# A change to a kernel

A Trainium2 kernel in raw Bass. Each change is traced through the code before it is run; then its result is given, and at the end why.

## The inputs

From the reference program:

~~~python
D_MODEL = 1024
BATCH = 1
SEQ = 1024
DEPTH = 1
DEC_BATCH = 8
DEC_SEQ = 1
PAST_LEN = 1024
PAGE_SIZE = 128
CHUNK = 128
A_GROUPS = 8
A_GROUP_DIM = 64
A_WIDTH = A_GROUPS * A_GROUP_DIM
HEAD_DIM = 64
HEADS_PER_GROUP = 4
DILATION_GROUPS = ((128, 1), (512, 4), (2048, 16))
N_DGROUPS = len(DILATION_GROUPS)
B_QK_WIDTH = N_DGROUPS * HEADS_PER_GROUP * HEAD_DIM
B_OUT_WIDTH = HEADS_PER_GROUP * HEAD_DIM
ROPE_THETA = 10000.0
IN_SPLITS = (A_WIDTH, 2 * A_WIDTH, 2 * A_WIDTH + B_QK_WIDTH, 2 * A_WIDTH + 2 * B_QK_WIDTH,
             2 * A_WIDTH + 3 * B_QK_WIDTH, 2 * A_WIDTH + 3 * B_QK_WIDTH + D_MODEL)
IN_WIDTH = 2 * A_WIDTH + 3 * B_QK_WIDTH + 2 * D_MODEL
N_EXPERT_GROUPS = 4
EXPERTS_PER_GROUP = 8
N_EXPERTS = N_EXPERT_GROUPS * EXPERTS_PER_GROUP
TOP_K = 2
D_EXPERT = 512
MOE_BLOCK = 128
EPS = 1e-6
kernel_name = 'gated_gmlp_dilated_swa_hiermoe_step'
~~~

The reference program's inputs, by name, type and shape:

~~~text
x_prompt: float32 [1, 1024, 1024]
x_sample: float32 [8, 1, 1024]
cache_kv_g0: float32 [1, 8, 128, 2, 4, 64]
cache_kv_g1: float32 [1, 8, 512, 2, 4, 64]
cache_kv_g2: float32 [1, 8, 1024, 2, 4, 64]
norm1_g: float32 [1, 1024]
w_in: float32 [1, 1024, 5376]
b_in: float32 [1, 5376]
a_ln_g: float32 [1, 512]
a_ln_b: float32 [1, 512]
w_spatial: float32 [1, 8, 128, 128]
b_spatial: float32 [1, 8, 128]
w_a_proj: float32 [1, 512, 1024]
w_b_proj: float32 [1, 256, 1024]
w_o: float32 [1, 1024, 1024]
norm2_g: float32 [1, 1024]
w_group_router: float32 [1, 1024, 4]
b_group_router: float32 [1, 4]
w_expert_router: float32 [1, 1024, 32]
b_expert_router: float32 [1, 32]
w_gate: float32 [1, 32, 1024, 512]
w_up: float32 [1, 32, 1024, 512]
w_down: float32 [1, 32, 512, 1024]
final_norm_g: float32 [1024]
~~~

## The kernel

This version passes the check below. Parts that the changes do not touch are left out, as marked.

~~~python
from contextlib import ExitStack, contextmanager
import numpy as np
import concourse.bass as bass
from concourse import mybir
from concourse.alu_op_type import AluOpType as ALU
ACT = mybir.ActivationFunctionType
F32 = mybir.dt.float32
F32R = mybir.dt.float32r
I32 = mybir.dt.int32
X = mybir.AxisListType.X
P = 128
D = 1024
KD = D // P
SEQ = 1024
NS = 8
TOK = SEQ + NS
NT = SEQ // P
TILES = NT + 1
PAST = 1024
# ... lines 20 to 30 left out
NEG = -1.0e30
NE = 32
# ... lines 33 to 40 stand in the diff
AR = HW + 2 * H
COL_U, COL_VA, COL_Q, COL_K, COL_V = 0, AW, 2 * AW, 2 * AW + NG * HW, 2 * AW + 2 * NG * HW
# ... lines 43 to 55 left out
TC = 344
# ... lines 57 to 102 left out
def build(nc, a, out):
    ctx = ExitStack()
    with ctx:
# ... lines 106 to 109 left out
        def sem_b(name):
            return ctx.enter_context(nc.semaphore(name))
# ... lines 112 to 119 left out
        h2_d = scratch("moe_input", (TOK, D))
        ys_d = scratch("expert_rows", (2 * TOK, D))
        base = (nc.sbuf_base + 63) // 64 * 64
        top = nc.sbuf_usable_end
        class Region:
            def __init__(self, at, end=top):
                self.at, self.end = at, end
            def __call__(self, name, shape, dt=F32):
                size = int(np.prod(shape[1:])) * 4
                t = nc.alloc_sbuf_tensor_at(name, shape, dt, offset=self.at)
                self.at += (size + 31) // 32 * 32
                assert self.at <= self.end, (name, self.at, self.end)
                return t
        keep = Region(base)
# ... lines 134 to 141 stand in the diff
        ss = keep("square_sums", [P, TILES])
        rstd = keep("rstd", [P, TILES])
        hh_at = keep.at
# ... lines 145 to 147 left out
        raw_at = r0.at
# ... lines 149 to 151 left out
        r1_at = r0.at
        psum = ctx.enter_context(nc.psum_tensor("psum", [P, 8, 512], F32))
        def bank(i):
            return psum[:, i, :]
        def chain_of(eng, s):
            n = [0]
            def link(ins):
                n[0] += 1
                ins.then_inc(s, 1)
                eng.wait_ge(s, n[0])
# ... lines 162 to 264 left out
        with nc.Block() as block:
# ... lines 266 to 378 left out
            def _(act):
                def h_hi(t):
                    r = rows(t)
                    act.wait_ge(s_hT, t + 1)
                    for half in range(2):
                        src = bank(3 + 2 * (t % 2) + half).rearrange("p (k q) -> p k q", k=4)[:, :, 0:r]
# ... lines 385 to 401 left out
                def split_hi(c):
                    act.wait_ge(s_w[c % 2], 16 * (c // 2 + 1))
                    if c >= 2:
                        act.wait_ge(s_pj, FIRST_STEP[c - 1])
                    nc.scalar.activation(wh[:, c % 2].rearrange("p k n -> p (k n)"),
                                         raw[:, c % 2].rearrange("p k n -> p (k n)"),
                                         ACT.Copy).then_inc(s_wh, 1)
# ... lines 409 to 462 left out
                def split_lo(c):
                    dve.wait_ge(s_wh, c + 1)
                    nc.vector.tensor_tensor(wl[:, c % 2].rearrange("p k n -> p (k n)"),
                                            raw[:, c % 2].rearrange("p k n -> p (k n)"),
                                            wh[:, c % 2].rearrange("p k n -> p (k n)").bitcast(F32),
                                            ALU.subtract).then_inc(s_wl, 1)
# ... lines 469 to 839 left out
        with nc.Block() as block:
# ... lines 841 to 935 left out
            def _(act):
# ... lines 937 to 989 left out
                for s, (u, n, j) in enumerate(GS):
# ... lines 991 to 995 left out
                    x_ = gl[u % 2][:, n, j * TC:(j + 1) * TC]
# ... lines 997 to 999 left out
            def _(dve):
# ... lines 1001 to 1017 left out
                for t in range(TILES):
                    r = rows(t)
                    cols = slice(t * P, t * P + r)
# ... lines 1021 to 1063 left out
                def combine(t):
# ... lines 1065 to 1104 left out
                    else:
                        link(red)
                        vs = new[:].rearrange("p (g w) c -> p g w c", g=NG)
                        for g in range(NG):
# ... lines 1109 to 1111 left out
                            add = nc.vector.tensor_tensor(ocm[0:NS, :], ocm[0:NS, :], vs[:, g, 2, :], ALU.add)
# ... lines 1113 to 1115 left out
                for t in range(TILES + 1):
# ... lines 1117 to 1128 left out
                    if t:
                        r = rows(t - 1)
                        cols = slice((t - 1) * P, (t - 1) * P + r)
# ... lines 1132 to 1145 left out
                for s, (u, n, j) in enumerate(GS):
# ... lines 1147 to 1151 left out
                    x_ = gl[u % 2][:, n, j * TC:(j + 1) * TC]
# ... lines 1153 to 1164 left out
            def _(pe):
# ... lines 1166 to 1222 left out
                for s, (u, n, j) in enumerate(GS):
# ... lines 1224 to 1231 left out
                    xh, xl = (sah, sal) if u % 2 == 0 else (oh_, ol_)
# ... lines 1233 to 1249 left out
        xo = r5w("x_rows", [P, 2, D])
        jk5 = r5w("square_junk2", [P, D])
        g2row = r5w("norm2_row", [P, D])
# ... lines 1253 to 1260 stand in the diff
        ramp = rc("ramps", [P, 4 + NE + 2 * NBMAX + 1 + P])
        valid = rc("valid", [P, TILES])
        num = rc("assignment_numbers", [P, 2, 2 * TILES])
        gmx = rc("group_max", [P, TILES])
        v12 = rc("top_values", [P, 2, TILES])
# ... lines 1266 to 1273 stand in the diff
        rw = Region(wraw_at, wraw_at + 2 * 2048 * 4)
        oh = rw("chosen_onehots", [P, 2, TILES, NE])
        msk = rw("chosen", [P, TILES, NE])
        msum = rw("chosen_so_far", [P, TILES, NE])
        ohp = rw("place_onehot", [P, 2, TILES, P])
        w4 = rw("group_match", [P, 4])
        pen = rw("group_penalty", [P, 4])
        em = rw("expert_logits", [P, NE])
        wmt = rw("weighted_match", [P, NE])
# ... lines 1283 to 1307 stand in the diff
        s_mth = sem_b("merged_hi_ready")
        s_mtl = sem_b("merged_lo_ready")
        s_wop = sem_b("w_o_products")
# ... lines 1311 to 1330 left out
        s_tm = sem_b("slot_table_products")
# ... lines 1332 to 1353 stand in the diff
        BY_DVE = [t for t in ORDER if t not in BY_PE]
# ... lines 1355 to 1359 left out
        s_sw = sem_b("silu_table_loaded")
# ... lines 1361 to 1363 left out
        r8 = Region(hh_at, r1_at)
        y1 = r8("first_rows", [P, TILES, D])
# ... lines 1366 to 1372 stand in the diff
        def summed(t):
# ... lines 1374 to 1387 left out
        s_gf = sem_b("final_gain_in")
# ... lines 1389 to 1411 stand in the diff
        def expert_of(eng, b):
            if isinstance(b, int) and b == 0:
                return 0
            return eng.value_load(blk[0:1, 0, bass.ds(b, 1)], min_val=0, max_val=NE - 1)
        @contextmanager
        def if_fresh(eng, b):
            if isinstance(b, int) and b == 0:
                yield
            else:
# ... lines 1421 to 1437 stand in the diff
            @block.sync
            def _(sp):
# ... lines 1440 to 1454 left out
                sp.dma_start(cbef[:], a["c_before"]).then_inc(s_fc, 16)
                sp.dma_start(cone[:], a["c_ones"]).then_inc(s_fc, 16)
                sp.dma_start(ramp[:], a["c_ramp"].partition_broadcast(P)).then_inc(s_fc, 16)
                sp.dma_start(valid[:], a["c_valid"]).then_inc(s_fc, 16)
                sp.dma_start(num[:], a["c_number"].rearrange("p c k t -> p c (k t)")).then_inc(s_fc, 16)
                for t in range(TILES):
                    r = rows(t)
# ... lines 1462 to 1495 stand in the diff
                for t in ORDER:
                    r = rows(t)
                    sp.dma_start(y1[0:r, t, :], ys_d[t * P:t * P + r]).then_inc(s_fi[t], 16)
                    sp.dma_start(y2[0:r, t, :], ys_d[TOK + t * P:TOK + t * P + r]).then_inc(s_fi[t], 16)
                for i, t in enumerate(ORDER):
                    sp.wait_ge(s_fo, i + 1)
                    sp.dma_start(y_rows[t], y2[0:rows(t), t, :]).then_inc(s_out, 16)
# ... lines 1503 to 1552 stand in the diff
                def tile_hi(t):
                    r = rows(t)
                    if t >= 2:
                        act.wait_ge(s_wop, t - 1)
                    nc.scalar.copy(mth[:, t % 2, :, 0:r], mrg[:, :, token_cols(t)]).then_inc(s_mth, 1)
# ... lines 1558 to 1575 left out
                for t in range(TILES):
# ... lines 1577 to 1581 left out
                    else:
# ... lines 1583 to 1645 stand in the diff
                for i, t in enumerate(ORDER):
# ... lines 1647 to 1659 left out
            def _(dve):
                link = chain_of(dve, s_c5)
                def tile_lo(t):
                    r = rows(t)
                    dve.wait_ge(s_mth, t + 1)
                    nc.vector.tensor_tensor(mtl[:, t % 2, :, 0:r], mrg[:, :, token_cols(t)],
                                            mth[:, t % 2, :, 0:r].bitcast(F32), ALU.subtract).then_inc(s_mtl, 1)
                def add_rows(t):
                    r = rows(t)
                    dve.wait_ge(s_wop, t + 1)
# ... lines 1670 to 1673 left out
                    for half in range(2):
                        cols = slice(512 * half, 512 * half + 512)
                        nc.vector.tensor_tensor(x2[0:r, t % 2, cols], bank(2 * (t % 2) + half)[0:r, :],
                                                xo[0:r, t % 2, cols], ALU.add).then_inc(s_x2, 1)
# ... lines 1678 to 1688 left out
                def choose(t):
# ... lines 1690 to 1713 left out
                    V.tensor_tensor(msk[0:r, t, :], oh[0:r, 0, t, :], oh[0:r, 1, t, :], ALU.add).then_inc(s_mk, 1)
                    dve.wait_ge(s_mk, 2 * t + 1)
                    if t:
                        V.tensor_tensor(msum[:, t, :], msum[:, t - 1, :], msk[:, t, :], ALU.add).then_inc(s_mk, 1)
# ... lines 1718 to 1720 left out
                def place(t):
                    r = rows(t)
                    dve.wait_ge(s_rn, t + 1)
                    V.tensor_tensor(trk[0:r], oh[0:r, :, t, :],
                                    rank_bank(t)[0:r, 0:NE].unsqueeze(1).to_broadcast([r, 2, NE]),
# ... lines 1726 to 1739 stand in the diff
                link(V.memset(msk[:, NT, :], 0.0))
# ... lines 1741 to 1745 left out
                for t in range(TILES):
                    if t + 1 < TILES:
                        tile_lo(t + 1)
                    if t == 0:
                        dve.wait_ge(s_rc, 16 * 6)
                        V.tensor_tensor(wr[:], wr[:], g2col[:].unsqueeze(2).to_broadcast([P, KD, 36]),
                                        ALU.mult).then_inc(s_wr, 1)
# ... lines 1753 to 1761 left out
                        place(t - 2)
# ... lines 1763 to 1770 stand in the diff
                dve.wait_ge(s_fe, 1)
# ... lines 1772 to 1779 left out
                V.tensor_tensor(cmpo[:], ramp[0:NE, RB:RB + NBMAX], bank(1)[0:NE, 64:65].to_broadcast([NE, NBMAX]),
# ... lines 1781 to 1811 stand in the diff
                    link(V.tensor_scalar(owner, bank(7)[0:1, 0:NBMAX], float(NE - 1), None, ALU.min))
                    link(V.memset(fresh[:, 0:1], 1.0))
# ... lines 1814 to 1819 stand in the diff
                    link(V.tensor_reduce(pg[:], ge[:], X, ALU.add))
                    link(V.reciprocal(pg[:], pg[:]))
                    dve.wait_ge(s_vx, 1)
                    link(V.tensor_scalar(wmx[:], v12[:, 1], 1.0, None, ALU.add))
                    link(V.reciprocal(wmx[:], wmx[:]))
# ... lines 1825 to 1865 stand in the diff
                        t = ORDER[i]
# ... lines 1867 to 1869 left out
                        nc.vector.scalar_tensor_tensor(y1[0:r, t, :], y1[0:r, t, :], gate2[0:r, t, 0:1],
                                                       x_row(t), ALU.mult, ALU.add).then_inc(s_f1, 1)
                        dve.wait_ge(s_f1, n + 1)
                        nc.vector.scalar_tensor_tensor(y1[0:r, t, :], y2[0:r, t, :], gate2[0:r, t, 1:2],
                                                       y1[0:r, t, :], ALU.mult, ALU.add).then_inc(s_f2, 1)
                    if i:
# ... lines 1876 to 1880 left out
                        nc.vector.scalar_tensor_tensor(y2[0:r, t, :], summed(t), rstd[0:r, t:t + 1],
                                                       gfr[0:r, :], ALU.mult, ALU.mult).then_inc(s_fo, 1)
            @block.tensor
            def _(pe):
# ... lines 1885 to 1926 left out
                for t in range(TILES):
# ... lines 1928 to 1936 left out
                    products(t, 1, range(KD)).then_inc(s_wop, 1)
# ... lines 1938 to 1963 left out
                pe.wait_ge(s_cmo, 1)
# ... lines 1965 to 2038 stand in the diff
                    pe.wait_ge(s_fx[t], 16)
# ... lines 2040 to 2042 left out
                    for half in range(2):
                        cols = slice(512 * half, 512 * half + 512)
# ... lines 2045 to 2055 left out
def _constants():
# ... lines 2057 to 2065 left out
    for g, d in enumerate((1, 4, NT)):
        order = tokens.reshape(SEQ // d, d).T.reshape(-1)
        pos = np.concatenate([order, np.full(P, PAST)]).astype(f)
# ... lines 2069 to 2095 left out
~~~

## The check

Each version is built for the chip and then run in the instruction-level simulator with its race detector on. The run must end, and the outputs must be finite and agree with the reference within bounds. A version can fail by a data race, a semaphore race, a deadlock, NaN or inf, wrong values, a read of memory that it has not written, or a refusal by the build. The simulator fills memory that was never written with NaN and refuses most reads of bytes that still belong to an earlier tile.

## Change 1, to the kernel above

~~~diff
--- before.py
+++ after.py
@@ -33,8 +33,10 @@
 NEG_GROUPS = 4
 PER_GROUP = 8
 DE = 512
-BLK = 128
+BLK = 64
 NBMAX = NE + 2 * TOK // BLK
+NR = TOK // BLK + 1
+HD = D // 2
 NONE = 1 << 12
 assert NONE > 2 * TOK
 CW = 256
@@ -134,8 +136,6 @@
         ident = keep("ident", [P, P])
         logits = keep("logits", [P, TILES, 36])
         gate2 = keep("gate2", [P, TILES, 2])
-        blk = keep("block_table", [1, 2, NBMAX], I32)
-        nblk = keep("n_blocks", [1, 2], I32)
         bcol = keep("bias_columns", [P, ZW // P])
         eps = keep("epsilon", [P, 1])
         mv = keep("va_moments", [P, TILES, 2])
@@ -1253,8 +1253,10 @@
         UN = 6
         rc_at = (top - 3328) // 64 * 64
         wraw_at = rc_at - UN * 2048 * 4
-        wraw = nc.alloc_sbuf_tensor_at("expert_raw", [P, UN, 2048], F32, offset=wraw_at)
         assert r5.at <= wraw_at
+        SET0 = (wraw_at - raw_at) // 4
+        assert UN * 2048 <= SET0
+        wraw = nc.alloc_sbuf_tensor_at("expert_raw", [P, SET0 + UN * 2048], F32, offset=raw_at)
         rc = Region(rc_at)
         cbef = rc("before", [P, P])
         cone = rc("ones", [P, P])
@@ -1266,8 +1268,10 @@
         ge = rc("group_exp", [P, TILES, 4])
         pg = rc("group_prob", [P, TILES])
         wmx = rc("value_sum", [P, TILES])
-        cmpo = rc("owner_compare", [NE, NBMAX])
-        btf = rc("block_table_float", [1, 2, NBMAX])
+        odd_ = rc("block_is_odd", [1, NBMAX // 2])
+        hcol = rc("half_offset", [P, 1])
+        pairs_ = rc("n_pairs", [1, 1])
+        assert rc.at <= top
         R4, R32, RB, R128 = 0, 4, 4 + NE, 4 + NE + NBMAX
         RP = R128 + NBMAX + 1
         NA = 2 * TILES
@@ -1283,25 +1287,30 @@
         wm1 = rw("match_max", [P, 1])
         trk = rw("rank_terms", [P, 2, NE])
         rk = rw("rank", [P, 2])
-        cm9 = rw("rank_compare", [P, 2, TILES])
+        cm9 = rw("rank_compare", [P, 2, NR])
         cnt = rw("blocks_in_expert", [P, 2, TILES])
         pos = rw("place", [P, 2])
-        cm32 = rw("total_compare", [NE, TILES])
+        cm32 = rw("total_compare", [NE, NR])
         nbc = rw("expert_blocks", [NE, 1])
         nbb = rw("expert_blocks_wide", [NE, P])
         bsum = rw("block_number", [P, 2, TILES])
         rh = Region(r1_at + 4 * 8192, r1_at + 5 * 8192)
         tfb = rh("first_block_terms", [P, TILES, NE])
         ohb = rh("block_onehot", [P, 2, TILES, NBMAX])
+        cmpo = rh("owner_compare", [NE, NBMAX])
+        btf = rh("block_table_float", [1, 3, NBMAX])
         s_fc = sem_b("routing_consts_in")
         s_ui = [sem_b(f"expert_half_in{u}") for u in range(UN)]
         SLOT = [2, 3, 4, 5, 0, 1]
+        USED = (0, 2, 1, 3, 4, 5)
+        def raw_half(base, u):
+            return wraw[:, base + 2048 * SLOT[u]:base + 2048 * SLOT[u] + 2048]
         gate_v = a["w_gate"][0].rearrange("e (u k p) n -> e u p k n", u=2, p=P)
         up_v = a["w_up"][0].rearrange("e (u k p) n -> e u p k n", u=2, p=P)
         down_v = a["w_down"][0].rearrange("e (u k p) n -> e u p k n", u=2, p=P)
-        def load_half(sp, u, e):
+        def load_half(sp, u, e, odd):
             src = (gate_v, up_v, down_v)[u // 2]
-            sp.dma_start(wraw[:, SLOT[u]].rearrange("p (k n) -> p k n", k=(2 if u >= 4 else 4)),
+            sp.dma_start(raw_half(0 if odd else SET0, u).rearrange("p (k n) -> p k n", k=(2 if u >= 4 else 4)),
                          src[bass.ds(e, 1), u % 2].rearrange("o p k n -> (o p) k n")).then_inc(s_ui[u], 16)
         s_rc = sem_b("router_consts_in")
         s_xi = [sem_b(f"x_rows_in{i}") for i in range(2)]
@@ -1332,22 +1341,21 @@
         s_cmo = sem_b("owner_compare_ready")
         s_own = sem_b("owners_counted")
         ra = Region(hh_at, raw_at)
-        weh = ra("expert_hi", [P, UN, 2048], F32R)
-        rows_at = ra.at
-        xTh = ra("block_T_hi", [P, KD, P], F32R)
-        xTl = ra("block_T_lo", [P, KD, P], F32R)
-        sil = ra("silu_gate", [P, DE])
-        hid = ra("hidden", [P, DE])
-        hTh = ra("hidden_T_hi", [P, 4, P], F32R)
-        hTl = ra("hidden_T_lo", [P, 4, P], F32R)
-        wel = Region(raw_at, r1_at)("expert_lo", [P, UN, 2048], F32R)
+        wx = ra("expert_weights", [P, UN, 2048])
+        xT = ra("block_T", [P, KD, P])
+        sil = ra("silu_gate", [BLK, DE])
+        hid = ra("hidden", [BLK, DE])
+        hT = ra("hidden_T", [P, 4, BLK])
+        yb = ra("block_out", [P, HD])
         r7 = Region(r1_at, wraw_at)
-        xg = r7("block_rows", [P, 2, D])
-        yb = r7("block_out", [P, D])
+        xg = r7("block_rows", [P, D])
         idx = r7("block_tokens", [P, 1], I32)
         odx = r7("block_out_rows", [P, 1], I32)
-        tab = r7("slot_table", [P, 2 * NBMAX], I32)
+        tab = r7("slot_table", [P, 2 * NBMAX + 4], I32)
         tbf = r7("second_choice", [P, NBMAX])
+        OUT_AT = NBMAX + 4
+        blk = r7("block_table", [1, 3, NBMAX], I32)
+        nblk = r7("n_blocks", [1, 3], I32)
         NPRE = 6
         ORDER = [NT] + list(range(NT))
         BY_PE = [1, 3, 5]
@@ -1366,7 +1374,7 @@
         y2 = r8("second_rows", [P, TILES, D])
         jk8 = r8("square_junk3", [P, D])
         dg = r8("gate_diagonals", [P, len(BY_PE), 2, P])
-        xl = Region(wraw_at + 2 * 2048 * 4)("x_rows_final_rest", [P, TILES - NPRE, D])
+        xl = Region(wraw_at + 2 * 2048 * 4, rc_at)("x_rows_final_rest", [P, TILES - NPRE, D])
         y_rows = [out[0][0, t * P:(t + 1) * P] for t in range(NT)] + [out[1].rearrange("b s d -> (b s) d")]
         def x_row(t):
             return xf[0:rows(t), t, :] if t < NPRE else xl[0:rows(t), t - NPRE, :]
@@ -1389,23 +1397,19 @@
         s_fi = [sem_b(f"expert_rows_in{t}") for t in range(TILES)]
         s_fx = [sem_b(f"x_rows_in_final{t}") for t in range(TILES)]
         s_bt = sem_b("block_table_ready")
-        s_uh = [sem_b(f"{n}_hi_ready") for n in ("gate", "up", "down")]
-        s_ul = [sem_b(f"{n}_lo_ready") for n in ("gate", "up", "down")]
-        s_um = [sem_b(f"{n}_multiplied") for n in ("gate", "up", "down")]
-        s_lh = sem_b("last_down_hi_ready")
-        s_ll = sem_b("last_down_lo_ready")
+        s_uc = [sem_b(f"expert_half_copied{u}") for u in range(UN)]
+        s_gu = sem_b("gate_up_multiplied")
+        s_dn = sem_b("down_multiplied")
         s_tb = sem_b("slot_table_ready")
         s_ix = sem_b("block_tokens_copied")
         s_ox = sem_b("block_out_rows_copied")
         s_xg = sem_b("block_rows_in")
         s_xT = sem_b("block_transposed")
-        s_xh = sem_b("block_T_hi_ready")
-        s_xl = sem_b("block_T_lo_ready")
+        s_xc = [sem_b(f"block_T_copied{i}") for i in range(2)]
         s_si = sem_b("silu_ready")
         s_hd = sem_b("hidden_ready")
         s_hT7 = sem_b("hidden_transposed")
-        s_th = sem_b("hidden_T_hi_ready")
-        s_tl = sem_b("hidden_T_lo_ready")
+        s_hc = sem_b("hidden_T_copied")
         s_xz = sem_b("block_rows_cleared")
         s_y = sem_b("block_out_ready")
         s_yo = sem_b("block_out_stored")
@@ -1421,17 +1425,32 @@
                 with eng.If(eng.value_load(blk[0:1, 1, bass.ds(b, 1)], min_val=0, max_val=1) > 0):
                     yield
         def over_blocks(eng, body):
-            body(0, 0, 0)
+            body(0, 0)
             eng.wait_ge(s_bt, 1)
             n = eng.value_load(nblk[0:1, 0:1], min_val=NE, max_val=NBMAX)
             last2 = eng.value_load(nblk[0:1, 1:2], min_val=NE - 2, max_val=NBMAX - 2)
-            body(1, 0, 1)
+            body(1, 1)
             with eng.Fori(2, NBMAX - 1, 2) as b:
                 with eng.If(b < n):
-                    body(b, b, 0)
+                    body(b, 0)
                     with eng.If(b + 1 < n):
-                        body(b + 1, b, 1)
+                        body(b + 1, 1)
             return last2
+        def raw_base(eng, b):
+            if isinstance(b, int) and b == 0:
+                return SET0
+            return eng.value_load(blk[0:1, 2, bass.ds(b, 1)], min_val=0, max_val=SET0)
+        def copy_half(eng, copy, u, b):
+            with if_fresh(eng, b):
+                e = expert_of(eng, b)
+                base = raw_base(eng, b)
+                eng.wait_ge(s_ui[u], 16 * e + 16)
+                if u < 4 and later(b, 1):
+                    eng.wait_ge(s_gu, 2 * b - 1 + u % 2)
+                if u >= 4 and later(b, 1):
+                    eng.wait_ge(s_dn, 2 * b - 1 + u % 2)
+                src = raw_half(base, u) if isinstance(base, int) else wraw[:, bass.ds(base + 2048 * SLOT[u], 2048)]
+                copy(wx[:, u], src).then_inc(s_uc[u], 1)
         def later(b, d):
             return not isinstance(b, int) or b >= d
         with nc.Block() as block:
@@ -1462,34 +1481,44 @@
                     if t + 2 < TILES:
                         load_tile(t + 2)
                     if t < 4:
-                        load_half(sp, t, 0)
+                        load_half(sp, USED[t], 0, 0)
                     sp.wait_ge(s_x2, 2 * (t + 1))
                     sp.dma_start(x2_d[t * P:t * P + r], x2[0:r, t % 2, :]).then_inc(s_x2o[t % 2], 16)
+                    if t == NT:
+                        for u in USED[:4]:
+                            sp.wait_ge(s_ui[u], 16)
+                            load_half(sp, u, 1, 1)
                     sp.wait_ge(s_h2, t + 1)
                     sp.dma_start(h2_d[t * P:t * P + r], h2[0:r, t % 2, :]).then_inc(s_h2o[t % 2], 16)
                 for i in range(2):
                     sp.wait_ge(s_x2o[i], 16 * len(range(i, TILES, 2)))
                     sp.wait_ge(s_h2o[i], 16 * len(range(i, TILES, 2)))
-                def load(e, halves):
-                    for u in halves:
-                        sp.wait_ge(s_ul[u // 2], 2 * e - 1 + u % 2)
-                        load_half(sp, u, e)
-                load(1, range(1))
-                sp.wait_ge(s_tb, 1)
+                sp.wait_ge(s_tb, 2)
                 sp.wait_ge(s_xg, 16)
-                load(1, range(1, 2))
-                for u in range(4, UN):
-                    load_half(sp, u, 0)
-                load(1, range(2, 4))
-                with sp.Fori(2, NE) as e:
-                    load(e, range(4))
-                    load(e - 1, range(4, UN))
-                load(NE - 1, range(4, UN))
+                for u in USED[4:]:
+                    load_half(sp, u, 0, 0)
+                for u in USED[4:]:
+                    sp.wait_ge(s_ui[u], 16)
+                    load_half(sp, u, 1, 1)
+                copied, landed = sp.alloc_register("awaited_copies"), sp.alloc_register("awaited_bytes")
+                def load(e, odd):
+                    sp.reg_mov(copied, e - 1)
+                    sp.reg_mov(landed, 16 * e)
+                    for u in USED:
+                        sp.wait_ge(s_uc[u], 1)
+                        sp.wait_ge(s_uc[u], copied)
+                        sp.wait_ge(s_ui[u], 32)
+                        sp.wait_ge(s_ui[u], landed)
+                        load_half(sp, u, e, odd)
+                with sp.Fori(2, NE - 1, 2) as e:
+                    load(e, 0)
+                    load(e + 1, 1)
                 sp.wait_ge(s_bt, 1)
                 sp.dma_start(gfr[:], a["final_norm_g"].partition_broadcast(P)).then_inc(s_gf, 16)
                 for t in range(TILES):
                     if t == NPRE:
-                        sp.wait_ge(s_ul[0], 2 * NE)
+                        for u in range(2):
+                            sp.wait_ge(s_uc[u], NE - 1)
                     sp.dma_start(x_row(t), x2_d[t * P:t * P + rows(t)]).then_inc(s_fx[t], 16)
                 last2 = sp.value_load(nblk[0:1, 1:2], min_val=NE - 2, max_val=NBMAX - 2)
                 sp.wait_ge(s_yo, 16 * last2 + 32)
@@ -1503,50 +1532,49 @@
                 sp.wait_ge(s_out, 16 * TILES)
             @block.gpsimd
             def _(pool):
-                for buf in (1, 0):
-                    pool.wait_ge(s_wop, TILES - buf)
-                    pool.memset(xg[:, buf], 0.0).then_inc(s_xz, 1)
-                pool.wait_ge(s_xz, 2)
+                pool.wait_ge(s_wop, TILES)
+                pool.memset(xg[:], 0.0).then_inc(s_xz, 1)
+                pool.wait_ge(s_xz, 1)
                 for i in range(2):
                     pool.wait_ge(s_h2o[i], 16 * len(range(i, TILES, 2)))
-                pool.wait_ge(s_tb, 1)
+                pool.wait_ge(s_tb, 2)
                 count = pool.alloc_register("awaited_count")
-                def gather(b, buf):
-                    if later(b, 2):
-                        pool.wait_ge(s_xT, b - 1)
-                    if later(b, 1):
-                        pool.wait_ge(s_xg, 16 * b)
-                    if later(b, 2):
-                        nc.gpsimd.tensor_copy(idx[:], tab[:, bass.ds(b, 1)]).then_inc(s_ix, 1)
-                        pool.reg_mov(count, b - 1)
-                        pool.wait_ge(s_ix, 1)
-                        pool.wait_ge(s_ix, count)
-                    pool.indirect_dma_start(xg[:, buf], None, h2_d[:, :],
-                                            bass.IndirectOffsetOnAxis(ap=idx[:] if later(b, 2) else tab[:, b:b + 1],
-                                                                      axis=0),
+                ys_halves = ys_d[:, :].rearrange("r (h c) -> (r h) c", h=2)
+                def fetch(ap):
+                    pool.indirect_dma_start(xg[:], None, h2_d[:, :], bass.IndirectOffsetOnAxis(ap=ap, axis=0),
                                             bounds_check=TOK - 1, oob_is_err=False).then_inc(s_xg, 16)
+                def gather(b):
+                    pool.reg_mov(count, b + 3)
+                    pool.wait_ge(s_xT, 4)
+                    pool.wait_ge(s_xT, count)
+                    nc.gpsimd.tensor_copy(idx[:], tab[:, bass.ds(b + 3, 1)]).then_inc(s_ix, 2)
+                    pool.reg_mov(count, b + 1)
+                    pool.wait_ge(s_ix, 2)
+                    pool.wait_ge(s_ix, count)
+                    fetch(idx[:])
                 def scatter(b):
                     if later(b, 1):
                         pool.wait_ge(s_yo, 16 * b)
-                    nc.gpsimd.tensor_copy(odx[:], tab[:, bass.ds(b + NBMAX, 1)]).then_inc(s_ox, 1)
+                    nc.gpsimd.tensor_copy(odx[:], tab[:, bass.ds(b + OUT_AT, 1)]).then_inc(s_ox, 1)
                     pool.reg_mov(count, b + 1)
                     pool.wait_ge(s_ox, 1)
                     pool.wait_ge(s_ox, count)
-                    pool.reg_mov(count, 2 * b + 2)
-                    pool.wait_ge(s_ox, 1)
                     pool.wait_ge(s_y, count)
-                    pool.indirect_dma_start(ys_d[:, :], bass.IndirectOffsetOnAxis(ap=odx[:], axis=0),
-                                            yb[:], None, bounds_check=2 * TOK - 1,
+                    pool.indirect_dma_start(ys_halves, bass.IndirectOffsetOnAxis(ap=odx[:], axis=0),
+                                            yb[:], None, bounds_check=4 * TOK - 1,
                                             oob_is_err=False).then_inc(s_yo, 16)
-                def body(b, even, odd):
-                    gather(b + 1, 1 - odd)
-                    if later(b, 2):
-                        scatter(b - 2)
-                gather(0, 0)
+                def body(b, odd):
+                    if odd:
+                        gather(b)
+                    if later(b, 1):
+                        scatter(b - 1)
+                fetch(tab[:, 0:1])
+                pool.wait_ge(s_xT, 2)
+                fetch(tab[:, 2:3])
                 last2 = over_blocks(pool, body)
-                scatter(last2)
                 scatter(last2 + 1)
-                pool.wait_ge(s_xg, 16 * last2 + 48)
+                pairs = pool.value_load(nblk[0:1, 2:3], min_val=NE // 2, max_val=NBMAX // 2)
+                pool.wait_ge(s_xg, 16 * pairs + 32)
                 pool.wait_ge(s_yo, 16 * last2 + 32)
             @block.scalar
             def _(act):
@@ -1583,63 +1611,41 @@
                         copy_T(t)
                         root(t)
                 act.wait_ge(s_wop, TILES)
-                def split_hi(m, b):
-                    with if_fresh(act, b):
-                        e = expert_of(act, b)
-                        for u in (2 * m, 2 * m + 1):
-                            act.wait_ge(s_ui[u], 16 * e + 16)
-                            if later(b, 1):
-                                act.wait_ge(s_um[m], 2 * b - 1 + u % 2)
-                            nc.scalar.copy(weh[:, u], wraw[:, SLOT[u]]).then_inc(s_uh[m], 1)
-                split_hi(0, 0)
-                split_hi(1, 0)
+                copy_half(act, nc.scalar.copy, 0, 0)
+                copy_half(act, nc.scalar.copy, 1, 0)
                 act.wait_ge(s_ge, 1)
                 nc.scalar.activation(ge[:], ge[:], ACT.Exp).then_inc(s_gx, 1)
                 act.wait_ge(s_vd, 1)
                 nc.scalar.activation(v12[:, 1], v12[:, 1], ACT.Exp).then_inc(s_vx, 1)
                 act.wait_ge(s_vx, 1)
-                nc.scalar.activation(sil[:, 0:1], v12[:, 1, 0:1], ACT.Silu).then_inc(s_sw, 1)
+                nc.scalar.activation(sil[:, 0:1], v12[0:BLK, 1, 0:1], ACT.Silu).then_inc(s_sw, 1)
                 act.wait_ge(s_sw, 1)
                 def silu(b):
-                    act.wait_ge(s_um[0], 2 * b + 2)
+                    act.wait_ge(s_gu, 2 * b + 2)
                     if later(b, 1):
                         act.wait_ge(s_hd, b)
-                    nc.scalar.activation(sil[:], bank(0), ACT.Silu).then_inc(s_si, 1)
-                def rows_hi(b):
+                    nc.scalar.activation(sil[:], psum[BLK:P, 0, :], ACT.Silu).then_inc(s_si, 1)
+                def rows_copied(b):
                     act.wait_ge(s_xT, b + 1)
-                    for half in range(2):
-                        nc.scalar.copy(xTh[:, 4 * half:4 * half + 4].rearrange("p k q -> p (k q)"),
-                                       bank(2 + half)).then_inc(s_xh, 1)
-                def hidden_hi(b):
+                    nc.scalar.copy(xT[:, 0:4].rearrange("p k q -> p (k q)"), bank(2)).then_inc(s_xc[0], 2)
+                def hidden_copied(b):
                     act.wait_ge(s_hT7, b + 1)
-                    nc.scalar.copy(hTh[:].rearrange("p k q -> p (k q)"), bank(4)).then_inc(s_th, 1)
-                def out_rows(b):
-                    act.wait_ge(s_um[2], 2 * b + 2)
+                    nc.scalar.copy(hT[:].rearrange("p k q -> p (k q)"), bank(4)[:, 0:4 * BLK]).then_inc(s_hc, 1)
+                def body(b, odd):
                     if later(b, 1):
-                        act.wait_ge(s_yo, 16 * b)
-                    for half in range(2):
-                        nc.scalar.copy(yb[:, 512 * half:512 * half + 512], bank(5 + half)).then_inc(s_y, 1)
-                def body(b, even, odd):
+                        copy_half(act, nc.scalar.copy, 0, b)
+                        silu(b - 1)
+                    if not odd:
+                        rows_copied(b)
                     if later(b, 1):
-                        split_hi(0, b)
-                        silu(b - 1)
-                    rows_hi(b)
-                    if later(b, 1):
-                        split_hi(1, b)
-                    if later(b, 2):
-                        out_rows(b - 2)
-                    if later(b, 1):
-                        hidden_hi(b - 1)
-                        split_hi(2, b - 1)
+                        copy_half(act, nc.scalar.copy, 1, b)
+                        hidden_copied(b - 1)
+                        copy_half(act, nc.scalar.copy, 4, b - 1)
                 last2 = over_blocks(act, body)
                 silu(last2 + 1)
-                for u in range(2):
-                    act.wait_ge(s_ui[4 + u], 16 * NE)
-                    nc.scalar.copy(weh[:, u], wraw[:, SLOT[4 + u]]).then_inc(s_lh, 1)
-                act.wait_ge(s_hT7, last2 + 2)
-                nc.scalar.copy(xTh[:, 0:4].rearrange("p k q -> p (k q)"), bank(4)).then_inc(s_th, 1)
-                out_rows(last2)
-                out_rows(last2 + 1)
+                hidden_copied(last2 + 1)
+                copy_half(act, nc.scalar.copy, 4, last2 + 1)
+                act.wait_ge(s_uc[5], NE)
                 for n, t in enumerate(BY_PE):
                     for c in range(2):
                         nc.scalar.mul(dg[:, n, c, :], ident[:], gate2[:, t, c:c + 1]).then_inc(s_dg, 1)
@@ -1726,14 +1732,16 @@
                                     ALU.mult).then_inc(s_rr, 1)
                     dve.wait_ge(s_rr, t + 1)
                     link(V.tensor_reduce(rk[0:r, :], trk[0:r], X, ALU.add))
-                    link(V.tensor_tensor(cm9[0:r], rk[0:r, :].unsqueeze(2).to_broadcast([r, 2, TILES]),
-                                         ramp[0:r, R128:R128 + TILES].unsqueeze(1).to_broadcast([r, 2, TILES]),
+                    link(V.tensor_tensor(cm9[0:r], rk[0:r, :].unsqueeze(2).to_broadcast([r, 2, NR]),
+                                         ramp[0:r, R128:R128 + NR].unsqueeze(1).to_broadcast([r, 2, NR]),
                                          ALU.is_ge))
                     link(V.tensor_reduce(cnt[0:r, :, t], cm9[0:r], X, ALU.add))
                     link(V.scalar_tensor_tensor(pos[0:r, :], cnt[0:r, :, t], -float(BLK), rk[0:r, :],
                                                 ALU.mult, ALU.add))
                     for c in range(2):
-                        link(V.tensor_scalar(ohp[0:r, c, t, :], ramp[0:r, RP:RP + P], pos[0:r, c:c + 1],
+                        link(V.tensor_scalar(ohp[0:r, c, t, :].rearrange("p (two q) -> p two q", two=2),
+                                             ramp[0:r, RP + P - BLK:RP + P].unsqueeze(1).to_broadcast([r, 2, BLK]),
+                                             pos[0:r, c:c + 1],
                                              num[0:r, 1, c * TILES + t:c * TILES + t + 1],
                                              ALU.is_equal, ALU.mult))
                 link(V.memset(oh[:, :, NT, :], 0.0))
@@ -1763,8 +1771,8 @@
                 place(NT - 1)
                 choose(NT)
                 dve.wait_ge(s_tot, 1)
-                link(V.tensor_tensor(cm32[:], ramp[0:NE, R128:R128 + TILES],
-                                     bank(0)[0:NE, 0:1].to_broadcast([NE, TILES]), ALU.is_lt))
+                link(V.tensor_tensor(cm32[:], ramp[0:NE, R128:R128 + NR],
+                                     bank(0)[0:NE, 0:1].to_broadcast([NE, NR]), ALU.is_lt))
                 link(V.tensor_reduce(nbc[:], cm32[:], X, ALU.add))
                 V.tensor_scalar(nbb[:], nbc[:].to_broadcast([NE, P]), 1.0, None, ALU.max).then_inc(s_nb, 1)
                 place(NT)
@@ -1781,31 +1789,18 @@
                                 ALU.is_ge).then_inc(s_cmo, 1)
                 normed(NT)
                 link = chain_of(dve, s_c6)
-                def split_lo(m, b):
-                    with if_fresh(dve, b):
-                        e = expert_of(dve, b)
-                        for u in (2 * m, 2 * m + 1):
-                            dve.wait_ge(s_uh[m], 2 * e + 1 + u % 2)
-                            nc.vector.tensor_tensor(wel[:, u], wraw[:, SLOT[u]], weh[:, u].bitcast(F32),
-                                                    ALU.subtract).then_inc(s_ul[m], 1)
                 def hidden(b):
                     dve.wait_ge(s_si, b + 1)
-                    dve.wait_ge(s_um[1], 2 * b + 2)
                     if later(b, 1):
                         dve.wait_ge(s_hT7, b)
-                    nc.vector.tensor_tensor(hid[:], bank(1), sil[:], ALU.mult).then_inc(s_hd, 1)
-                def rows_lo(b):
-                    for half in range(2):
-                        dve.wait_ge(s_xh, 2 * b + half + 1)
-                        nc.vector.tensor_tensor(
-                            xTl[:, 4 * half:4 * half + 4].rearrange("p k q -> p (k q)"), bank(2 + half),
-                            xTh[:, 4 * half:4 * half + 4].rearrange("p k q -> p (k q)").bitcast(F32),
-                            ALU.subtract).then_inc(s_xl, 1)
-                def hidden_lo(b):
-                    dve.wait_ge(s_th, b + 1)
-                    nc.vector.tensor_tensor(hTl[:].rearrange("p k q -> p (k q)"), bank(4),
-                                            hTh[:].rearrange("p k q -> p (k q)").bitcast(F32),
-                                            ALU.subtract).then_inc(s_tl, 1)
+                    nc.vector.tensor_tensor(hid[:], psum[0:BLK, 0, :], sil[:], ALU.mult).then_inc(s_hd, 1)
+                def rows_copied(b):
+                    dve.wait_ge(s_xT, b + 2)
+                    nc.vector.tensor_copy(xT[:, 4:8].rearrange("p k q -> p (k q)"), bank(3)).then_inc(s_xc[1], 2)
+                def out_rows(b):
+                    dve.wait_ge(s_dn, 2 * b + 2)
+                    dve.wait_ge(s_ox, b + 1)
+                    nc.vector.tensor_copy(yb[:], bank(5)).then_inc(s_y, 1)
                 def block_table():
                     owner, fresh = btf[:, 0, :], btf[:, 1, :]
                     dve.wait_ge(s_own, 1)
@@ -1814,6 +1809,14 @@
                     link(V.tensor_tensor(fresh[:, 1:], owner[:, 1:], owner[:, 0:NBMAX - 1], ALU.not_equal))
                     link(V.tensor_copy(nblk[:, 0:1], bank(7)[0:1, 64:65]))
                     link(V.tensor_scalar(nblk[:, 1:2], bank(7)[0:1, 64:65], -2.0, None, ALU.add))
+                    odds = ramp[0:1, RB:RB + NBMAX].rearrange("p (b two) -> p two b", two=2)[:, 1]
+                    link(V.tensor_tensor(odd_[:], odds, bank(7)[0:1, 64:65].to_broadcast([1, NBMAX // 2]), ALU.is_lt))
+                    link(V.tensor_reduce(pairs_[:], odd_[:], X, ALU.add))
+                    link(V.tensor_copy(nblk[:, 2:3], pairs_[:]))
+                    set_ = btf[:, 2, :]
+                    link(V.tensor_copy(blk[:, 2, :], owner))
+                    link(V.tensor_scalar(blk[:, 2, :], blk[:, 2, :], 1, None, ALU.bitwise_and))
+                    link(V.tensor_scalar(set_, blk[:, 2, :], -float(SET0), float(SET0), ALU.mult, ALU.add))
                     V.tensor_copy(blk[:], btf[:]).then_inc(s_bt, 1)
                 def gates():
                     dve.wait_ge(s_gx, 1)
@@ -1825,41 +1828,42 @@
                     link(V.tensor_tensor(gate2[:, :, 0], pg[:], wmx[:], ALU.mult))
                     link(V.tensor_tensor(gate2[:, :, 1], gate2[:, :, 0], v12[:, 1], ALU.mult))
                 dve.wait_ge(s_h2, TILES)
-                split_lo(0, 0)
+                copy_half(dve, nc.vector.tensor_copy, 2, 0)
                 dve.wait_ge(s_tm, 1)
                 prod = bank(4)[:, 0:NBMAX]
                 link(V.tensor_scalar(tbf[:], prod, float(TOK - NONE), -float(TOK), ALU.is_ge, ALU.mult))
-                V.scalar_tensor_tensor(tab[:, 0:NBMAX], prod, float(NONE), tbf[:], ALU.add, ALU.add).then_inc(s_tb, 1)
-                link(V.tensor_scalar(tab[:, NBMAX:2 * NBMAX], prod, float(NONE), None, ALU.add))
+                link(V.tensor_scalar(tab[:, NBMAX:OUT_AT], prod[:, 0:4], 0.0, float(NONE), ALU.mult, ALU.add))
+                for two in range(2):
+                    half = slice(BLK * two, BLK * two + BLK)
+                    V.scalar_tensor_tensor(
+                        tab[half, 0:NBMAX].rearrange("p (s e) -> p e s", e=2)[:, 0],
+                        prod[half].rearrange("p (s e) -> p e s", e=2)[:, two], float(NONE),
+                        tbf[half].rearrange("p (s e) -> p e s", e=2)[:, two], ALU.add, ALU.add).then_inc(s_tb, 1)
+                link(V.tensor_scalar(hcol[:], cbef[:, BLK:BLK + 1], -1.0, float(2 * NONE + 1), ALU.mult, ALU.add))
+                link(V.tensor_scalar(tab[:, OUT_AT:OUT_AT + NBMAX], prod, 2.0, hcol[:], ALU.mult, ALU.add))
                 V.tensor_tensor(ge[:], logits[:, :, 0:4], gmx[:].unsqueeze(2).to_broadcast([P, TILES, 4]),
                                 ALU.subtract).then_inc(s_ge, 1)
                 V.tensor_tensor(v12[:, 1], v12[:, 1], v12[:, 0], ALU.subtract).then_inc(s_vd, 1)
-                def body(b, even, odd):
+                copy_half(dve, nc.vector.tensor_copy, 3, 0)
+                def body(b, odd):
                     if later(b, 1):
-                        split_lo(0, b)
+                        copy_half(dve, nc.vector.tensor_copy, 2, b)
                         hidden(b - 1)
-                    else:
-                        split_lo(1, 0)
-                    rows_lo(b)
+                    if not odd:
+                        rows_copied(b)
                     if later(b, 1):
-                        split_lo(1, b)
-                        hidden_lo(b - 1)
-                        split_lo(2, b - 1)
+                        copy_half(dve, nc.vector.tensor_copy, 3, b)
+                        if later(b, 2):
+                            out_rows(b - 2)
+                        copy_half(dve, nc.vector.tensor_copy, 5, b - 1)
                     else:
                         block_table()
                         gates()
                 last2 = over_blocks(dve, body)
-                def last_lo(u):
-                    dve.wait_ge(s_lh, u + 1)
-                    nc.vector.tensor_tensor(wel[:, u], wraw[:, SLOT[4 + u]], weh[:, u].bitcast(F32),
-                                            ALU.subtract).then_inc(s_ll, 1)
-                last_lo(0)
                 hidden(last2 + 1)
-                last_lo(1)
-                dve.wait_ge(s_th, last2 + 2)
-                nc.vector.tensor_tensor(xTl[:, 0:4].rearrange("p k q -> p (k q)"), bank(4),
-                                        xTh[:, 0:4].rearrange("p k q -> p (k q)").bitcast(F32),
-                                        ALU.subtract).then_inc(s_tl, 1)
+                out_rows(last2)
+                copy_half(dve, nc.vector.tensor_copy, 5, last2 + 1)
+                out_rows(last2 + 1)
                 dve.wait_ge(s_gf, 16)
                 for i in range(TILES + 1):
                     if i < TILES and ORDER[i] not in BY_PE:
@@ -1965,74 +1969,61 @@
                 nc.tensor.matmul(bank(7)[0:1, 0:NBMAX], cone[0:NE, 0:1], cmpo[:], start=True, stop=True) \
                     .then_inc(s_own, 1)
                 keep_busy(18)
-                def rows_T(b, buf):
-                    pe.wait_ge(s_xg, 16 * b + 16)
-                    if later(b, 1):
-                        pe.wait_ge(s_xl, 2 * b)
+                count = pe.alloc_register("awaited_hidden")
+                def rows_T(b):
+                    pe.wait_ge(s_xg, 8 * b + 16)
                     for k in range(KD):
                         m = nc.tensor.transpose(bank(2 + k // 4)[:, (k % 4) * P:(k % 4 + 1) * P],
-                                                xg[:, buf, k * P:(k + 1) * P], ident[:])
-                    m.then_inc(s_xT, 1)
-                def gate_up(m_, b):
+                                                xg[:, k * P:(k + 1) * P], ident[:])
+                        if k % 4 == 3:
+                            m.then_inc(s_xT, 1)
+                def gate_up(b, odd):
                     e = expert_of(pe, b)
+                    for u in range(2):
+                        if not odd:
+                            pe.wait_ge(s_xc[u], b + 2)
+                        for m_ in (1, 0):
+                            pe.wait_ge(s_uc[2 * m_ + u], e + 1)
+                        for k in range(4):
+                            x_ = xT[:, 4 * u + k, BLK * odd:BLK * odd + BLK]
+                            for m_, at in ((1, 0), (0, BLK)):
+                                m = nc.tensor.matmul(psum[at:at + BLK, 0, :], x_,
+                                                     wx[:, 2 * m_ + u, 512 * k:512 * k + 512],
+                                                     start=(u == 0 and k == 0), stop=(u == 1 and k == 3))
+                        m.then_inc(s_gu, 1)
+                def hidden_T(b):
+                    pe.reg_mov(count, b + 1)
+                    pe.wait_ge(s_hd, 1)
+                    pe.wait_ge(s_hd, count)
                     if later(b, 1):
-                        pe.wait_ge((s_si, s_hd)[m_], b)
+                        pe.wait_ge(s_hc, b)
+                    for k in range(4):
+                        m = nc.tensor.transpose(bank(4)[:, k * BLK:(k + 1) * BLK], hid[:, k * P:(k + 1) * P],
+                                                ident[0:BLK, 0:BLK])
+                    m.then_inc(s_hT7, 1)
+                def down(b):
+                    e = expert_of(pe, b)
+                    pe.wait_ge(s_hc, b + 1)
+                    if later(b, 1):
+                        pe.wait_ge(s_y, b)
                     for u in range(2):
-                        pe.wait_ge(s_ul[m_], 2 * e + 1 + u)
-                        if m_ == 0:
-                            pe.wait_ge(s_xl, 2 * b + 1 + u)
-                        for k in range(4):
-                            cols = slice(512 * k, 512 * k + 512)
-                            h_, l_ = weh[:, 2 * m_ + u, cols], wel[:, 2 * m_ + u, cols]
-                            xh, xl = xTh[:, 4 * u + k], xTl[:, 4 * u + k]
-                            for i, (x_, w_) in enumerate(((xh, h_), (xh, l_), (xl, h_))):
-                                m = nc.tensor.matmul(bank(m_), x_, w_, start=(u == 0 and k == 0 and i == 0),
-                                                     stop=(u == 1 and k == 3 and i == 2))
-                        m.then_inc(s_um[m_], 1)
-                def hidden_T(b):
-                    pe.wait_ge(s_hd, b + 1)
+                        pe.wait_ge(s_uc[4 + u], e + 1)
+                        for k in range(2):
+                            for half, at in ((0, 0), (1, BLK)):
+                                cols = slice(1024 * k + 512 * half, 1024 * k + 512 * half + 512)
+                                m = nc.tensor.matmul(psum[at:at + BLK, 5, :], hT[:, 2 * u + k], wx[:, 4 + u, cols],
+                                                     start=(u == 0 and k == 0), stop=(u == 1 and k == 1))
+                        m.then_inc(s_dn, 1)
+                def body(b, odd):
+                    gate_up(b, odd)
+                    if odd:
+                        rows_T(b + 1)
                     if later(b, 1):
-                        pe.wait_ge(s_tl, b)
-                    for k in range(4):
-                        m = nc.tensor.transpose(bank(4)[:, k * P:(k + 1) * P], hid[:, k * P:(k + 1) * P], ident[:])
-                    m.then_inc(s_hT7, 1)
-                def down(b, halves=range(2), last=False):
-                    if not last:
-                        e = expert_of(pe, b)
-                    if 0 in halves:
-                        pe.wait_ge(s_tl, b + 1)
-                        if later(b, 1):
-                            pe.wait_ge(s_y, 2 * b)
-                    for u in halves:
-                        if last:
-                            pe.wait_ge(s_ll, u + 1)
-                        else:
-                            pe.wait_ge(s_ul[2], 2 * e + 1 + u)
-                        at = u if last else 4 + u
-                        for k in range(2):
-                            for half in range(2):
-                                cols = slice(1024 * k + 512 * half, 1024 * k + 512 * half + 512)
-                                h_, l_ = weh[:, at, cols], wel[:, at, cols]
-                                xTa, xTb = (xTh, xTl) if last else (hTh, hTl)
-                                xh, xl = xTa[:, 2 * u + k], xTb[:, 2 * u + k]
-                                for i, (x_, w_) in enumerate(((xh, h_), (xh, l_), (xl, h_))):
-                                    m = nc.tensor.matmul(bank(5 + half), x_, w_,
-                                                         start=(u == 0 and k == 0 and i == 0),
-                                                         stop=(u == 1 and k == 1 and i == 2))
-                        m.then_inc(s_um[2], 1)
-                def body(b, even, odd):
-                    rows_T(b, odd)
-                    if later(b, 2):
-                        down(b - 2)
-                    if later(b, 1):
-                        hidden_T(b - 1)
-                    gate_up(0, b)
-                    gate_up(1, b)
+                        down(b - 1)
+                    hidden_T(b)
+                rows_T(0)
                 last2 = over_blocks(pe, body)
-                down(last2, [0])
-                hidden_T(last2 + 1)
-                down(last2, [1])
-                down(last2 + 1, last=True)
+                down(last2 + 1)
                 pe.wait_ge(s_dg, 2 * len(BY_PE))
                 keep_busy(45)
                 for n, t in enumerate(BY_PE):
~~~

### Trace

1. Hunks in order.
 - `BLK` 128→64, so `NBMAX` = 32 + 2064//64 = 64. `NR` = 1032//64 + 1 = 17 and `HD` = 512.
 - `blk`, `nblk` leave `keep` for `r7` and gain a third row or column.
 - `wraw` now spans two weight sets: element 0 (at `raw_at`) and `SET0` (at `wraw_at`).
 - `cmpo`, `btf` move to `rh`. `odd_`, `hcol`, `pairs_` join `rc`.
 - Hi/lo F32R splits become one fp32 copy `wx` with `s_uc[u]`. New: `s_gu`, `s_dn`, `s_xc`, `s_hc`.
 - sync: loads run two experts ahead. gpsimd: one gather per block pair, scatter of half rows.
 - scalar and vector: copies, `silu`, `hidden`, `out_rows`. tensor: gate and up share bank 0, down uses bank 5.

2. Space.
 - `rc`: 512+512+1184 (ramp, 293 columns)+64+160+64+96+160+64+64+128+32+32 = 3072, within 3328.
 - `rw`: 2304+1152+1152+9216+32+32+128+128+32+256+32+160+96+32+96+32+512+96 = 15488, within 16384.
 - `rh`: 1152+4608+256+768 = 6784, within 8192.
 - `ra` shrinks. The set at `raw_at` is 48 KiB, the size the removed `wel` had below `r1_at`, so it does not reach `r7`.

3. Does `place` still hit the right rows? `cnt` counts `R128` entries ≤ rank, and `cm32` counts entries < total as a ceiling. Both fit a ramp starting at 0, so `pos` = rank − 64·cnt lies in −64..−1. `ramp[0:r, RP + P - BLK:RP + P]`, the last 64 entries, fits if `RP` holds −128..−1, which the old code with `BLK` = P also required. `_constants` is left out, so its use of `BLK` and `NBMAX` cannot be seen. The one-hot is repeated over both halves, so `prod` repeats on partitions 0–63 and 64–127.

4. Slot table. Even column 2s receives block 2s on the lower half and block 2s+1 on the upper. Odd columns below 64 stay unwritten; are they read? Fetches use columns 0, 2 and `b + 3` for odd b: 4, 6, … 66. Columns 64–67 are written by the `tab[:, NBMAX:OUT_AT]` line, whose link precedes `s_tb`. Closed. An empty slot gives 4096 − 1032 = 3064 > 1031, so it is skipped. On output an empty slot gives 2·0 + 8192 or 8193, above 4127, also skipped. A filled slot gives 2·row + half provided `cbef[:, 64]` is 1 for p < 64, as its name "before" suggests. The `OUT_AT` write comes after `s_tb`, but scatters start only after `s_bt`, later on the vector queue behind a linked wait.

5. Gathers with the single `xg`. Fetch 0; `rows_T(0)` waits `s_xg` 16 and brings `s_xT` to 2; the pool then fetches column 2. At b = 1 `rows_T(2)` waits 8·2+16 = 32, `s_xT` = 4, and `gather(1)` waits 4 and fetches column 4. At b = 3 the values are 48, 6 and column 6. At b = 63 `gather` reads column 66. Each fetch follows the transposes that read the old rows. The final `16 * pairs + 32` matches 2 + (odd b below n): n = 32 gives 16 pairs and n = 33 also 16, within bounds 16..32.

6. `xT`. `rows_copied(2)` overwrites it while gate_up(1) might read it. The tensor queue issues `rows_T(2)` after `gate_up(1)`, and the skill's TensorE page says matmuls complete in program order, so `s_xT` ≥ 3 covers those reads. `s_xc` is 2 after block 0 and 4 after block 2, matching `b + 2`. Scalar reads bank 2 while transposes write bank 3: different banks.

7. Bank 0: up on partitions 0–63, gate on 64–127, both `start=True`. The skill's PSUM page clears written bits per bank × quadrant, so the groups are independent. Scalar reads 64–127 once `s_gu` is 2b+2, vector reads 0–63 after `s_si`. Next `gate_up` follows `hidden_T(b)`, which waited `s_hd` ≥ b+1. Bank 5 is split likewise; `out_rows` waits `s_dn` 2b+2 and the next `down` waits `s_y`. Each vector instruction has one PSUM tensor input, and the matmul operands are all plain fp32.

8. Weight sets. `load(e, 0)` waits `s_uc[u]` ≥ e−1, so the same set's expert e−2 is copied, and `s_ui[u]` ≥ 16e, so only one load per semaphore is in flight. First loop trip e = 2: copies ≥ 1, bytes ≥ 32. Middle e = 16: 15 and 256. Last e = 30, then 31: 30 copies, 496. `copy_half` waits 16e+16. `wx` reuse: u = 0 waits `s_gu` 2b−1, u = 1 waits 2b, and the half-5 copy for b−1 waits `s_dn` on the preceding `down`. Owner parity gives `set_` = `SET0` for even and 0 for odd. The largest slice ends exactly at `SET0 + UN * 2048`.

9. The parity line `V.tensor_scalar(blk[:, 2, :], blk[:, 2, :], 1, None, ALU.bitwise_and)` works in place on int32 with an integer 1. The skill says scalars are raw bits in this mode. An integer literal gives pattern 1 unless the builder turns it into a float, which is not shown. A final copy of `btf` fills `blk`, then `s_bt`.

10. Deadlock, first trips. PE body 0 ends in `hidden_T(0)`, waiting `s_hd` 1 from vector body 1, after copy 2 (`s_gu` ≥ 1, already met). PE body 1: `down(0)` needs `s_hc` 1 from scalar body 1 and halves 4, 5 of expert 0, loaded after `s_xg` 16. Vector body 2 reaches `out_rows(0)` needing `s_dn` 2 and `s_ox` 1; the pool's body 1 supplies `s_ox` after `gather(1)`, which needs only `rows_T(2)`. PE `down(1)` waits `s_y` 1, met there. Tail: `hidden(n−1)`, `out_rows(n−2)`, copy 5, `out_rows(n−1)` on vector; `down(n−1)` waits `s_y` n−1. No cycle appears.

11. `yb` and `odx`: scatter(b) waits `s_yo` 16b before writing `odx`, then raises `s_ox`; `out_rows(b)` waits for that, so the previous store is over.

12. Late overlaps. `xl` covers slots 2 and 3 of the `SET0` set, halves 0 and 1; the wait `s_uc` ≥ 31 covers expert 30, the last even one. `gfr` and `xf` load after `s_bt`, when `btf`, `ohb` and `cmpo` are finished. `y1`, `y2` follow all stores. Scalar's `dg` may lie in the odd set; `act.wait_ge(s_uc[5], NE)` covers the vector reads.

13. Earliest new write: expert 1's halves 0–3 go to `raw_at` + 16..48 KiB after `s_x2` 18, before the last `s_h2`. That `s_x2` follows every w_o product. Whether `x2`, `h2` or the norm rows sit there depends on left-out allocations. This cannot be decided on the page.

14. Weighing. No printed line gives a certain fault. The counts agree at first, middle and last trips, bounds hold, and reuse of `xg`, `xT`, `wx`, `yb` and the banks is ordered. The riskiest new access is the weight DMA into the alternate set, closed in the loop by the waits on `copied` and `landed`. Residual risks are the early load of step 13 and the integer mask of step 9. The forecast is a pass.

Verdict before the run: it passes the check (chance of passing: 72 in 100).

### Result

The version passed the check. It also gave the right result on a Trainium2 chip.

## Why change 1 passed

A near version failed with a data race:

~~~text
RaceCondition: Serialization hazard (Pool instruction with Q7 core 4 reading SBUF partitions 64-79 then Pool instruction with Q7 core 0 reading SBUF partitions 64-79): the earlier instruction completes at semaphore $192 >= 32 and engine Pool has only waited for $192 >= 16 when the current instruction issues; two Q7 cores both reading, or both writing, the same 16 SBUF partitions at the same time can corrupt data and hang the Pool engine (seen on trn2 hardware). Make the Pool engine wait for the earlier instruction's completion before it issues the current one.
Earlier instruction:
[cut]
~~~

From that version to this one:

~~~diff
--- before.py
+++ after.py
@@ -1548,7 +1548,5 @@
                     pool.wait_ge(s_xT, 4)
                     pool.wait_ge(s_xT, count)
-                    for two in range(2):
-                        half = slice(BLK * two, BLK * two + BLK)
-                        nc.gpsimd.tensor_copy(idx[half], tab[half, bass.ds(b + 3, 1)]).then_inc(s_ix, 1)
+                    nc.gpsimd.tensor_copy(idx[:], tab[:, bass.ds(b + 3, 1)]).then_inc(s_ix, 2)
                     pool.reg_mov(count, b + 1)
                     pool.wait_ge(s_ix, 2)
@@ -1972,4 +1970,5 @@
                     .then_inc(s_own, 1)
                 keep_busy(18)
+                count = pe.alloc_register("awaited_hidden")
                 def rows_T(b):
                     pe.wait_ge(s_xg, 8 * b + 16)
@@ -1994,8 +1993,9 @@
                         m.then_inc(s_gu, 1)
                 def hidden_T(b):
-                    pe.wait_ge(s_hd, b + 1)
+                    pe.reg_mov(count, b + 1)
+                    pe.wait_ge(s_hd, 1)
+                    pe.wait_ge(s_hd, count)
                     if later(b, 1):
                         pe.wait_ge(s_hc, b)
-                        pe.wait_ge(s_hc, 1)
                     for k in range(4):
                         m = nc.tensor.transpose(bank(4)[:, k * BLK:(k + 1) * BLK], hid[:, k * P:(k + 1) * P],
~~~

The easiest break is on the Pool queue, where one compute copy in `gather` runs among indirect DMAs. The line that keeps it right is `nc.gpsimd.tensor_copy(idx[:], tab[:, bass.ds(b + 3, 1)]).then_inc(s_ix, 2)`.

The rule, from the message: two Q7 cores reading the same 16 partitions need a wait on the earlier instruction. Cores count from the operand's start partition. The near version copied `idx[half]` in two instructions. The second starts at partition 64, so core 0 reads 64–79. In an instruction that starts at partition 0, core 4 reads them.

The earlier instruction is cut from the message. Likely it is the store of `scatter(1)` in body 2: it completes `s_yo` at 32, while Pool has waited only `16 * b` = 16. `gather(3)` follows in body 3 without waiting for that store. The second fetch is less likely: it also ends at 32, but `s_xT` 4 comes after `pe.wait_ge(s_xg, 8 * b + 16)` = 32 in `rows_T(2)`.

Now the copy starts at 0, and core 4 serves 64–79 in both. The increment of 2 keeps the counts: 2 after `gather(1)`, 4 after `gather(3)`, equal to `b + 1`.

The trace in hindsight. The forecast was right. Steps 5, 7, 8 and 10 carry it: gathers, banks, weight sets and the order of the first trips recount correctly. The trace did not ask which Q7 cores share partitions; step 5 followed `s_xT` and `s_xg` and left the `idx` copy and `s_ix` unexamined, the place where the near version failed. Steps 3 and 4 rest on ramp and `cbef` contents in left-out lines, step 12 on the placing of `gfr` and `xf`, and step 13 on left-out allocations. The pass in the simulator and the right result on the chip settle these, and step 9's integer mask, for this input.

To carry over. When a Pool copy runs beside indirect DMAs whose completion Pool has not awaited, check each operand's start partition: a slice starting at 64 gives partitions 64–79 to core 0, where a full-width operand gives them to core 4.
